# A change to a kernel

A Trainium2 kernel in Tile for eight cores. Each change is traced through the code before it is run; then its result is given, and at the end why.

## The inputs

From the reference program:

~~~python
D_MODEL = 2048
BATCH = 1
SEQ = 256
DEPTH = 2
N_A_LAYERS = DEPTH // 2
N_B_LAYERS = DEPTH - N_A_LAYERS
CONV_WIDTH = 31
N_HEADS = 16
HEAD_DIM = D_MODEL // N_HEADS
D_FF = -(-(8 * D_MODEL) // (3 * 256)) * 256
BRANCHES = ((128, 1), (512, 4), (2048, 16))
BLOCK = 128
RMS_EPS = 1e-6
LN_EPS = 1e-5
kernel_name = "yoco_conformer_dilated_alibi"
_drawn_inputs = setup_float32
def setup_float32(seed: int = 0) -> dict:
    key = jax.random.key(0)
    ks = jax.random.split(key, 24)
    D, F, W = D_MODEL, D_FF, CONV_WIDTH
    def dense(k, shape, fan_in):
        return jax.random.normal(k, shape, jnp.float32) * (fan_in ** -0.5)
    def gain(k, shape):
        return 1.0 + 0.02 * jax.random.normal(k, shape, jnp.float32)
    def bias(k, shape):
        return 0.02 * jax.random.normal(k, shape, jnp.float32)
    return {
        "x": jax.random.normal(ks[0], (BATCH, SEQ, D), jnp.float32),
        "a_norm_g": gain(ks[1], (N_A_LAYERS, D)),
        "conv_w1": dense(ks[2], (N_A_LAYERS, D, 2 * D), D),
        "conv_b1": bias(ks[3], (N_A_LAYERS, 2 * D)),
        "conv_dw": dense(ks[4], (N_A_LAYERS, W, D), W),
        "conv_dw_b": bias(ks[5], (N_A_LAYERS, D)),
        "conv_ln_g": gain(ks[6], (N_A_LAYERS, D)),
        "conv_ln_b": bias(ks[7], (N_A_LAYERS, D)),
        "conv_w2": dense(ks[8], (N_A_LAYERS, D, D), D),
        "conv_b2": bias(ks[9], (N_A_LAYERS, D)),
        "kv_norm_g": gain(ks[10], (D,)),
        "w_k": dense(ks[11], (D, D), D),
        "w_v": dense(ks[12], (D, D), D),
        "b_norm_g": gain(ks[13], (N_B_LAYERS, D)),
        "w_q": dense(ks[14], (N_B_LAYERS, D, D), D),
        "w_o": dense(ks[15], (N_B_LAYERS, D, D), D),
        "ffn_norm_g": gain(ks[16], (DEPTH, D)),
        "ffn_w_gate": dense(ks[17], (DEPTH, D, F), D),
        "ffn_w_up": dense(ks[18], (DEPTH, D, F), D),
        "ffn_w_down": dense(ks[19], (DEPTH, F, D), F),
        "final_norm_g": gain(ks[20], (D,)),
    }
def setup_float32(seed=0):
    import zlib
    import numpy as np
    out = dict(_drawn_inputs(seed))
    spreads = {}
    factors = {'a_norm_g': 3.868,
     'conv_b1': 3.753,
     'conv_ln_g': 3.528,
     'conv_ln_b': 4.124,
     'kv_norm_g': 7.289,
     'b_norm_g': 8.0,
     'ffn_norm_g': 3.105,
     'final_norm_g': 2.864}
    for name, (base, spread) in spreads.items():
        noise = np.random.default_rng([zlib.crc32(name.encode()), seed]).standard_normal(out[name].shape)
        drawn = base * np.exp(spread * noise) if base else spread * noise
        out[name] = __import__('jax').numpy.asarray(drawn.astype(out[name].dtype))
    for name, factor in factors.items():
        out[name] = (out[name] * factor).astype(out[name].dtype)
    return out
def setup_inputs():
    return {k: jnp.asarray(v).astype(jnp.bfloat16) for k, v in setup_float32(0).items()}
~~~

## The kernel

This version passes the check below. Parts that the changes do not touch are left out, as marked.

~~~python
import numpy as np
from concourse import mybir
import concourse.bass as bass
BF = mybir.dt.bfloat16
F16 = mybir.dt.float16
F32 = mybir.dt.float32
A = mybir.ActivationFunctionType
OP = mybir.AluOpType
AX = mybir.AxisListType
ET = mybir.EngineType
NC = 8
D = 2048
FF = 704
W = 31
WPS = (27, 25)
P = 128
CORES = ("core_a", "core_b", "hbm")
def input_shard_spec():
    last3 = (None, None, CORES)
    return {
        "conv_dw": last3,
        "conv_dw_b": (None, CORES),
# ... lines 23 to 35 left out
def _bias_table():
    q = np.arange(128, 256)[:, None]
    k = np.arange(256)[None, :]
    d = q - k
    mult = ((d <= 128).astype(np.float64) + (d % 4 == 0) + (d % 16 == 0)) * (d >= 0)
    lnm = np.log(np.maximum(mult, 1.0))
    out = np.zeros((8, 128, 2, 256), np.float32)
    for h in range(16):
        slope = 2.0 ** (-8.0 * (h + 1) / 16)
        out[h // 2, :, h % 2, :] = np.where(mult > 0, lnm - slope * d, -1e30)
    return out.reshape(8 * 128, 512)
def kernel(tc, ins, outs):
    nc = tc.nc
    V, S, T, G, SY = nc.vector, nc.scalar, nc.tensor, nc.gpsimd, nc.sync
# ... lines 50 to 65 left out
    with tc.sbuf_pool(name="sb", bufs=1) as pool, tc.psum_pool(name="ps", bufs=8) as pp:
        def sb(shape, dt, name, tag=None, bufs=None):
            kw = {}
            if tag:
                kw["tag"] = tag
            if bufs:
                kw["bufs"] = bufs
            return pool.tile(shape, dt, name=name, **kw)
        def bank(dt=F32):
            return pp.tile([P, 512] if dt == F32 else [P, 1024], dt, name="bank", tag="bank")
        def per_t(shape, dt, name):
            return [sb(shape, dt, f"{name}{t}") for t in range(2)]
# ... lines 78 to 91 left out
        with tc.collective(replica_groups=[list(range(8))], shared_outs=shared, sems=32) as cc, \
                tc.manual_schedule(engines={ET.PE, ET.DVE, ET.Activation, ET.Pool, ET.SP}):
            sem_i = [0]
            def send(dst, src, **pat):
                s = cc.sems[sem_i[0]]
                sem_i[0] += 1
                inc = cc.remote_dma_broadcast_einops(dst, src, remote_sem=s, **pat)
                cc.wait_inc(s, inc, acquire=[dst])
            wq_hist = []
            hold = [None]
            def after(ins_, other, why):
                tc.add_manual_dep(ins_, other.name,
                                  mybir.DependencyInfo(mybir.DependencyClass.Sync, mybir.DependencyReason.DATA),
                                  reason=why)
            deep = [3]
            rec = {}
            def wload(out, in_):
                depth = deep[0]
                ins_ = SY.dma_start(out=out, in_=in_).ins
                if hold[0] is not None:
                    after(ins_, hold[0], "leave the rings to the exchanges")
                    hold[0] = None
                if len(wq_hist) >= depth:
                    after(ins_, wq_hist[-depth], "keep the DMA rings shallow")
                wq_hist.append(ins_)
            warm = sb([P, 1], F32, "warm")
            V.memset(warm[:], 0.0)
            def table(func):
                S.activation(out=warm[:], in_=warm[:], func=func)
            x_sb = [sb([P, D], BF, f"x{t}", tag=f"xs{t}") for t in range(2)]
            k16 = sb([P, 496], F16, "k16")
            VR = [sb([P, P], BF, f"VR{i}") for i in range(5)]
            rows = {}
            pos = [0, 0, 0, 0, 0]
            def vload(eng, name, ap, n, which=0):
                rows[name] = (which, pos[which])
                eng.dma_start(out=VR[which][pos[which]:pos[which] + n, :], in_=ap)
                pos[which] += n
# ... lines 130 to 141 left out
            def late_loads():
                vload(G, "bg", ins["b_norm_g"].rearrange("o (k p) -> (o k) p", p=P), 16, 3)
                vload(G, "kvg", ins["kv_norm_g"].rearrange("(k p) -> k p", p=P), 16, 3)
            w1v = ins["conv_w1"][0].rearrange("(k p) f -> p k f", p=P)
            w1 = []
            def load_x(t):
                for hf in range(2):
                    (S if (t, hf) == (0, 1) else SY).dma_start(out=x_sb[t][:, 1024 * hf:1024 * hf + 1024],
                                 in_=ins["x"][0, t * P:(t + 1) * P, 1024 * hf:1024 * hf + 1024])
# ... lines 151 to 164 left out
            for c in range(2):
# ... lines 166 to 168 left out
                w2.append(w)
            def load_gu(l, g, depth, part=None):
                gv = ins["ffn_w_gate"][l].rearrange("(k p) f -> p k f", p=P)
                uv = ins["ffn_w_up"][l].rearrange("(k p) f -> p k f", p=P)
                c0, n, kk = ((0, 256, 4), (256, 448, 2))[g]
                deep[0] = depth
                halves = [sb([P, 8, 2 * n], BF, f"gu{l}_{g}{c}", tag=f"gu{g}{c}") for c in range(2)]
                todo = [(c, d, h) for c in range(2) for d in range(0, 8, kk) for h in range(2)]
                def some(m):
                    for c, d, h in todo[:m]:
                        ks = slice(8 * c + d, 8 * c + d + kk)
                        wload(halves[c][:, d:d + kk, h * n:(h + 1) * n], (gv, uv)[h][:, ks, c0:c0 + n])
                    del todo[:m]
                if part is None:
                    some(len(todo))
                    return halves
                some(part)
                return halves, some
            gu0a, more0 = load_gu(0, 0, 4, 4)
            gu = [gu0a, None]
            dn5 = sb([P, D], BF, "dn5")
# ... lines 190 to 194 left out
                def some(m):
                    for hf, k in todo[:m]:
                        lo = 64 if k == 5 else 0
                        r_ = k * P if k < 5 else FF - P
                        wload(w[k][lo:P, 1024 * hf:1024 * hf + 1024],
                              ins["ffn_w_down"][l, r_ + lo:r_ + P, 1024 * hf:1024 * hf + 1024])
                    del todo[:m]
# ... lines 202 to 215 left out
            def small(name, n=1):
                return sb([P, n], F32, name, tag=f"sm_{name}", bufs=2)
            def work(name, dt=F32, n=256, bufs=2):
                return sb([P, n], dt, name, tag=f"wk_{name}", bufs=bufs)
            def rsqrt(dst, src):
                n = src.shape[0]
                G.tensor_tensor(out=dst, in0=src, in1=mhalf[0:n, :], op=OP.pow)
            identb = sb([P, P], BF, "identb")
            V.tensor_copy(identb[:], ident16)
            VT = [None] * 5
            def vtrans(i):
                n = pos[i]
                vb = bank(BF)
                T.transpose(vb[:, 0:n], VR[i][0:n, :], identb[0:n, 0:n])
                VT[i] = sb([P, n], F32, f"VT{i}")
                V.tensor_copy(VT[i][:], vb[:, 0:n])
            def vec(name, i=0, n=1):
                w_, r_ = rows[name]
                return VT[w_][:, r_ + i:r_ + i + n]
# ... lines 235 to 242 left out
            def x_trans_pe(t, k0, k1):
                tb = bank(BF)
                for k in range(k1 - k0):
                    T.transpose(tb[:, k * P:(k + 1) * P], x_sb[t][:, (k0 + k) * P:(k0 + k + 1) * P], identb[:])
                return tb
            def x_trans(t, k0, k1, eng):
                x_trans_ev(t, k0, k1, eng, x_trans_pe(t, k0, k1))
            def x_trans_ev(t, k0, k1, eng, tb):
                n = k1 - k0
                if eng is V:
                    V.tensor_tensor(out=xgT[:, k0:k1, t * P:(t + 1) * P],
                                    in0=tb[:, 0:n * P].rearrange("p (k n) -> p k n", k=n),
                                    in1=vec("ag", k0, n).unsqueeze(2).to_broadcast([P, n, P]), op=OP.mult)
                else:
                    for k in range(n):
                        S.activation(out=xgT[:, k0 + k, t * P:(t + 1) * P], in_=tb[:, k * P:(k + 1) * P],
                                     func=A.Copy, scale=vec("ag", k0 + k))
            def warm_up(n):
                wz = bank()
                for i in range(n):
                    T.matmul(wz[:, 0:P], lhsT=oneb[:], rhs=oneb[:], start=True, stop=True)
            def x_sq(t):
                for hf in range(2):
                    S.activation(out=r7[t][:, 1024 * hf:1024 * hf + 1024].bitcast(BF), in_=x_sb[t][:, 1024 * hf:1024 * hf + 1024],
                                 func=A.Square, scale=float(D) ** -0.5, accum_out=ssx[t][:, hf:hf + 1])
            def x_ms(t):
                ms = small("ms")
                V.tensor_scalar(out=ms[:], in0=ssx[t][:, 0:1], scalar1=ssx[t][:, 1:2], scalar2=1e-6, op0=OP.add, op1=OP.add)
                dgx[t] = small("rs")
                rsqrt(dgx[t][:], ms[:])
            def x_dg(t):
                dg = work("dg", F16, P)
                V.tensor_scalar(out=dg[:], in0=ident16, scalar1=dgx[t][:], scalar2=None, op0=OP.mult)
                dgx[t] = dg
            def x_own(t):
                G.tensor_copy(xo[:, t, :], x_sb[t][:, bass.ds(pidg * 256, 256)])
            def x_rB(t):
                ps = bank()
                T.matmul(ps[:, 0:P], lhsT=oneb[:], rhs=dgx[t][:], start=True, stop=True)
                rB = sb([P, P], F32, "rB", tag="rB", bufs=2)
                S.activation(out=rB[:], in_=ps[:, 0:P], func=A.Copy)
                rBx[t] = rB
            def taps(eng, lst):
                for c, i in lst:
                    if eng is S:
                        S.activation(out=diag[:, c, i, :], in_=identb[:], func=A.Copy, scale=vec("dw", 2 * i + c))
                    else:
                        eng.tensor_scalar(out=diag[:, c, i, :], in0=identb[:], scalar1=vec("dw", 2 * i + c), scalar2=None, op0=OP.mult)
# ... lines 291 to 321 left out
            def conv_mm(t, cs=(0, 1)):
                if cs[0] == 0:
                    cps[t] = bank()
                    T.matmul(cps[t][:, 0:256], lhsT=oneb[0:1, :], rhs=dwb[:], start=True, stop=False, skip_group_check=True)
                pc = cps[t]
                n = WPS[t]
                for c in cs:
                    for i in range(n):
                        T.matmul(pc[:, c * P:(c + 1) * P], lhsT=ucv[:, c, t * P + i:t * P + i + P], rhs=diag[:, c, i, :],
                                 start=False, stop=False, skip_group_check=True)
            cv = {}
            def conv_dve(t, taps_):
                WP = WPS[t]
# ... lines 335 to 348 left out
            def conv_join(t):
                for c in range(2):
                    T.matmul(cps[t][:, c * P:(c + 1) * P], lhsT=cv["fin", t][:, c * P:(c + 1) * P], rhs=ident16,
                             start=False, stop=True, skip_group_check=True)
            def conv_stats(t):
                pc = cps[t]
                bs = sb([P, 6], F32, "bs", tag="bs", bufs=2)
                V.bn_stats(out=bs[:], in_=pc[:, 0:256])
                mv = small("mv", 2)
                V.bn_aggr(out=mv[:], in_=bs[:])
                mvi = V.scalar_tensor_tensor(out=mv[:, 1:2], in0=mv[:, 0:1], scalar=mv[:, 0:1], in1=mv[:, 1:2], op0=OP.mult, op1=OP.add)
                rec['mv', t] = mvi.ins
                send(r0[t][:], mv[:], repeat="R p f -> S p R f")
# ... lines 362 to 378 left out
            def ln_mm(t):
                zc, dl = lnp[t]
                tb = bank()
                for c in range(2):
                    T.matmul(tb[:, c * P:(c + 1) * P], lhsT=zc[:, c * P:(c + 1) * P], rhs=dl[:], start=True, stop=True)
                lnp[t] = tb
            def ln_b(t):
                tb = lnp[t]
                zs = work("zs", F16)
                for c in range(2):
                    rec['zs', t] = S.activation(out=zs[:, c * P:(c + 1) * P], in_=tb[:, c * P:(c + 1) * P], func=A.Silu,
                                 scale=vec("lng", c), bias=vec("lnb", c)).ins
                    if t == 0:
                        send(r1[t][:, :, c * P:(c + 1) * P], zs[:, c * P:(c + 1) * P], repeat="R p f -> S p R f")
                if t == 1:
                    send(r1[t][:], zs[:], repeat="R p f -> S p R f")
            hh = [[None, None] for _ in range(4)]
            def square(h32):
                sq = work("sq", BF)
                S.activation(out=sq[:], in_=h32, func=A.Square)
                return sq
            def stats(sq, dst):
                pst = bank()
                for c in range(2):
                    T.matmul(pst[:, 0:1], lhsT=sq[:, c * P:(c + 1) * P], rhs=invd[:], start=(c == 0), stop=(c == 1))
                sp = small("sp")
                V.tensor_scalar(out=sp[:], in0=pst[:, 0:1], scalar1=1e-6 / NC, scalar2=None, op0=OP.add)
                send(dst[:], sp[:], repeat="R p f -> S p R f")
# ... lines 407 to 433 left out
            def rstd_a(s_):
                s = small("st")
                V.tensor_reduce(out=s[:], in_=s_[:].rearrange("p r o -> p o r"), axis=AX.X, op=OP.add)
                rs = small("rs")
                rsqrt(rs[:], s[:])
                return rs
            def rstd_b(rs):
                dg = work("dg", F16, P)
                V.tensor_scalar(out=dg[:], in0=ident16, scalar1=rs[:], scalar2=None, op0=OP.mult)
                return dg
            def rstd_bcast(dg):
                ps = bank()
                T.matmul(ps[:, 0:P], lhsT=oneb[:], rhs=dg[:], start=True, stop=True)
                rB = sb([P, P], F32, "rB", tag="rB", bufs=2)
                S.activation(out=rB[:], in_=ps[:, 0:P], func=A.Copy)
                return rB
            def act_rhs(r, kt):
                return r[:, kt // 2, (kt % 2) * P:(kt % 2 + 1) * P]
            act = [None, None]
            last_mm = [None]
            GU = {"g0": (0, (0, 128)), "u0": (0, (256, 384)), "gx": (1, (256, 384)), "ux": (1, (640, 768)),
                  "g1": (1, (0, 128)), "u1": (1, (512,))}
            def gu_mm(r, wt, name, regs=(0, 1), ps=None, kts=range(16)):
                tl_, cols = GU[name]
                ps = ps or bank()
                for reg, col in enumerate(cols):
                    if reg not in regs:
                        continue
                    for kt in kts:
                        T.matmul(ps[:, reg * P:(reg + 1) * P], lhsT=wt[tl_][kt // 8][:, kt % 8, col:col + P],
                                 rhs=act_rhs(r, kt), start=(kt == 0), stop=(kt == 15), skip_group_check=True)
                return ps
            pair = [None, None]
            def gu_pair(r, wt, kts):
                if kts[0] == 0:
                    pair[:] = [bank(), bank()]
                for kt in kts:
                    for b_, name in enumerate(("gx", "ux")):
                        tl_, cols = GU[name]
                        for reg, col in enumerate(cols):
                            T.matmul(pair[b_][:, reg * P:(reg + 1) * P], lhsT=wt[tl_][kt // 8][:, kt % 8, col:col + P],
                                     rhs=act_rhs(r, kt), start=(kt == 0 and reg == 0), stop=(kt == 15), skip_group_check=True)
            gst = {}
            def both(rB):
                return rB[:].unsqueeze(1).to_broadcast([P, 2, P])
            def halves2(ap):
                return ap.rearrange("p (a n) -> p a n", a=2)
            def gu_ev(t, ps, name, rB):
                at = act[t]
                if name in ("g0", "g1", "gx"):
                    g = work("g")
                    s = work("s")
                    gst[t, name] = s
                    V.tensor_tensor(out=halves2(g[:]), in0=halves2(ps[:, 0:256]), in1=both(rB), op=OP.mult)
                    S.activation(out=s[:], in_=g[:], func=A.Tanh, scale=0.5)
                    if name == "gx":
                        w = work("w")
                        gst[t, "w"] = w
                        V.tensor_tensor(out=w[0:64, 0:P], in0=ps[64:128, P:2 * P], in1=rB[64:128, :], op=OP.mult)
                        V.scalar_tensor_tensor(out=s[64:128, P:2 * P], in0=s[0:64, P:2 * P], scalar=1.0, in1=g[0:64, P:2 * P],
                                               op0=OP.add, op1=OP.mult)
                        V.scalar_tensor_tensor(out=s[:, 0:P], in0=s[:, 0:P], scalar=1.0, in1=g[:, 0:P],
                                               op0=OP.add, op1=OP.mult)
                    else:
                        V.scalar_tensor_tensor(out=s[:], in0=s[:], scalar=1.0, in1=g[:], op0=OP.add, op1=OP.mult)
                elif name == "u0":
                    u = work("u")
                    V.tensor_tensor(out=halves2(u[:]), in0=halves2(ps[:, 0:256]), in1=both(rB), op=OP.mult)
                    V.scalar_tensor_tensor(out=at[:, 0:2 * P], in0=gst[t, "g0"][:], scalar=0.5, in1=u[:],
                                           op0=OP.mult, op1=OP.mult)
                elif name == "ux":
                    u = work("u")
                    w = gst[t, "w"]
                    s = gst[t, "gx"]
                    V.tensor_tensor(out=u[0:64, 0:P], in0=ps[64:128, 0:P], in1=rB[64:128, :], op=OP.mult)
                    V.tensor_tensor(out=u[64:128, 0:P], in0=ps[0:64, P:2 * P], in1=rB[0:64, :], op=OP.mult)
                    V.tensor_tensor(out=u[64:128, P:2 * P], in0=ps[64:128, P:2 * P], in1=rB[64:128, :], op=OP.mult)
                    V.tensor_tensor(out=w[64:128, P:2 * P], in0=ps[0:64, 0:P], in1=rB[0:64, :], op=OP.mult)
                    V.scalar_tensor_tensor(out=at[:, 4 * P:5 * P], in0=s[:, 0:P], scalar=0.5, in1=u[:, 0:P],
                                           op0=OP.mult, op1=OP.mult)
                    V.scalar_tensor_tensor(out=at[64:128, 5 * P:6 * P], in0=s[64:128, P:2 * P], scalar=0.5,
                                           in1=u[64:128, P:2 * P], op0=OP.mult, op1=OP.mult)
                else:
                    w = gst[t, "w"]
                    V.tensor_tensor(out=w[64:128, 0:P], in0=ps[0:64, 0:P], in1=rB[0:64, :], op=OP.mult)
                    V.tensor_tensor(out=w[0:64, P:2 * P], in0=ps[64:128, 0:P], in1=rB[64:128, :], op=OP.mult)
                    V.scalar_tensor_tensor(out=at[:, 2 * P:4 * P], in0=gst[t, "g1"][:], scalar=0.5, in1=w[:],
                                           op0=OP.mult, op1=OP.mult)
            def new_act(t):
                act[t] = sb([P, 6 * P], F16, "act", tag="act", bufs=2)
                G.memset(act[t][0:64, 5 * P:6 * P], 0.0)
            ev = [0]
            def evac(dst, src):
                ev[0] ^= 1
                if ev[0]:
                    rec['ev'] = V.tensor_copy(dst, src).ins
                else:
                    rec['ev'] = S.activation(out=dst, in_=src, func=A.Copy).ins
            dsrc = [None, None]
            kord = [(0, 1, 4, 5, 2, 3)]
            def dn0(t, w, bs=(0, 1, 2, 3), mid=None):
                if bs[0] == 0:
                    dsrc[t] = sb([P, 16 * P], F16, f"s3_{t}", tag=f"xs{t}")
                src = dsrc[t]
                pss = [bank() for b in bs]
                for kts in (kord[0][:4], kord[0][4:]):
                    for b, ps in zip(bs, pss):
                        for j in range(4):
                            ct = 4 * b + j
                            for kt in kts:
                                T.matmul(ps[:, j * P:(j + 1) * P], lhsT=w[kt][:, ct * P:(ct + 1) * P],
                                         rhs=act[t][:, kt * P:(kt + 1) * P], start=(kt == kord[0][0] and j == 0), stop=(kt == kord[0][5]),
                                         skip_group_check=True)
                        if mid and b == bs[0] and kts[0] == kord[0][0]:
                            mid()
                        if kts[-1] == kord[0][5]:
                            evac(src[:, b * 512:(b + 1) * 512], ps[:])
                if bs[-1] == 3:
                    send(r3[t][:], src[:].rearrange("p (s f) -> p s f", s=8), rearrange="R p S f -> S p R f")
            def reduce0(t):
                ps = bank()
                for R in range(8):
                    T.matmul(ps[:, 0:256], lhsT=ident16, rhs=r3[t][:, R, :], start=(R == 0), stop=(R == 7))
                h2 = hh[1][t]
                pay = work("pay", F16)
                V.tensor_tensor(out=h2[:], in0=ps[:, 0:256], in1=hh[1][t][:], op=OP.add)
                rec['p4', t] = V.tensor_copy(pay[:], h2[:]).ins
                send(r4[t][:], pay[:], repeat="R p f -> S p R f")
                hh[2][t] = h2
                return square(h2[:])
# ... lines 564 to 577 left out
            def fold_qkv(i, ks):
                w = wqkv[i]
                nm = "bg" if i < 2 else "kvg"
                for k in ks:
                    if k % 8 > 4:
                        S.activation(out=w[:, k, :].bitcast(F16), in_=w[:, k, :], func=A.Copy, scale=vec(nm, (i % 2) * 8 + k))
                        continue
                    V.tensor_scalar(out=w[:, k, :].bitcast(F16), in0=w[:, k, :], scalar1=vec(nm, (i % 2) * 8 + k),
                                    scalar2=None, op0=OP.mult)
# ... lines 587 to 589 left out
            def qk_mm(t, a):
                ps = bank()
                for c in range(2):
                    for kt in range(16):
                        w = wqkv[2 * a + kt // 8]
                        T.matmul(ps[:, c * P:(c + 1) * P], lhsT=w[:, kt % 8, c * P:(c + 1) * P].bitcast(F16),
                                 rhs=act_rhs(r4[t], kt), start=(kt == 0), stop=(kt == 15))
                return ps
            def qk_ev(t, a, ps, rB):
                dst = (qT, kT)[a]
                V.tensor_tensor(out=dst[:, :, t * P:(t + 1) * P], in0=ps[:, 0:256].rearrange("p (a n) -> p a n", a=2),
                                in1=rB[:].unsqueeze(1).to_broadcast([P, 2, P]), op=OP.mult)
            vps = [None, None]
            def v_mm(t, kts):
                if vps[t] is None:
                    vps[t] = bank()
                for kt in kts:
                    T.matmul(vps[t][:, 0:256], lhsT=act_rhs(r4[t], kt), rhs=wqkv[4 + kt // 8][:, kt % 8, :].bitcast(F16),
                             start=(kt == 0), stop=(kt == 15))
            def v_ev(t, rs):
                V.tensor_scalar(out=vv_[t][:], in0=vps[t][:, 0:256], scalar1=rs[:], scalar2=None, op0=OP.mult)
            def scores(t):
                nk = (t + 1) * P
                pss = []
                for h in range(2):
                    ps = bank()
                    T.matmul(ps[:, 0:nk], lhsT=qT[:, h, t * P:(t + 1) * P], rhs=kT[:, h, 0:nk], start=True, stop=True)
                    pss.append(ps)
                lg = sb([P, 2, 256], F32, "lg", tag="lg", bufs=1)
                pe = sb([P, 2, 256], F32, "pe", tag="pe", bufs=1)
                pn = sb([P, 2, 256], F16, "pn", tag="pn", bufs=2)
                nm = small("nm", 2)
                den = small("den", 2)
                rd = small("rd", 2)
                for h in range(2):
                    V.scalar_tensor_tensor(out=lg[:, h, 0:nk], in0=pss[h][:, 0:nk], scalar=float(P) ** -0.5,
                                           in1=btab[:, h, 256 - nk:256], op0=OP.mult, op1=OP.add)
                    V.tensor_reduce(out=nm[:, h:h + 1], in_=lg[:, h, 0:nk], axis=AX.X, op=OP.max, negate=True)
                    S.activation(out=pe[:, h, 0:nk], in_=lg[:, h, 0:nk], func=A.Exp, bias=nm[:, h:h + 1],
                                 accum_out=den[:, h:h + 1])
                for h in range(2):
                    V.reciprocal(out=rd[:, h:h + 1], in_=den[:, h:h + 1])
                    V.tensor_scalar(out=pn[:, h, 0:nk], in0=pe[:, h, 0:nk], scalar1=rd[:, h:h + 1], scalar2=None, op0=OP.mult)
                return pn
            pvt = [None, None]
            def pv_t(t, pn):
                tb = bank(F16)
                nb = t + 1
                for h in range(2):
                    for kb in range(nb):
                        T.transpose(tb[:, (h * nb + kb) * P:(h * nb + kb + 1) * P], pn[:, h, kb * P:(kb + 1) * P], ident16)
                pT = work("pT", F16, 512)
                S.activation(out=pT[:, 0:2 * nb * P], in_=tb[:, 0:2 * nb * P], func=A.Copy)
                pvt[t] = pT
            def pv(t):
                pT = pvt[t]
                nb = t + 1
                ps = bank()
                for h in range(2):
                    for kb in range(nb):
                        T.matmul(ps[:, h * P:(h + 1) * P], lhsT=vv_[kb][:, h * P:(h + 1) * P],
                                 rhs=pT[:, (h * nb + kb) * P:(h * nb + kb + 1) * P], start=(kb == 0), stop=(kb == nb - 1))
                at = work("att", F16)
                rec['att', t] = V.tensor_copy(at[:], ps[:, 0:256]).ins
                send(r5[t][:], at[:], repeat="R p f -> S p R f")
            def load_wo():
                w = sb([P, 16, 256], BF, "wo", tag="xgT")
                v = ins["w_o"][0].rearrange("(k p) f -> p k f", p=P)
                for c in range(4):
                    wload(w[:, 4 * c:4 * c + 4, :], v[:, 4 * c:4 * c + 4, :])
                return w
            wops = [None, None]
            def wo_mm(t, w, cs):
                if wops[t] is None:
                    wops[t] = bank()
                ps = wops[t]
                for c in cs:
                    for kt in range(16):
                        T.matmul(ps[:, c * P:(c + 1) * P], lhsT=w[:, kt, c * P:(c + 1) * P], rhs=act_rhs(r5[t], kt),
                                 start=(kt == 0), stop=(kt == 15))
            def wo_out(t):
                ps = wops[t]
                h3 = work("u")
                pay = work("pay", F16)
                V.tensor_tensor(out=h3[:], in0=ps[:, 0:256], in1=hh[2][t][:], op=OP.add)
                for c in range(2):
                    rec['p6', t] = V.tensor_scalar(out=pay[:, c * P:(c + 1) * P], in0=h3[:, c * P:(c + 1) * P],
                                                   scalar1=vec("fg", 2 + c), scalar2=None, op0=OP.mult).ins
                send(r6[t][:], pay[:], repeat="R p f -> S p R f")
                h3h = work("h3h", F16)
                V.tensor_copy(h3h[:], h3[:])
                return square(h3[:]), h3h
            def tok_res(t, h3h):
                tb = bank(F16)
                for c in range(2):
                    T.transpose(tb[:, c * P:(c + 1) * P], h3h[:, c * P:(c + 1) * P], ident16)
                h3t = work("h3t", F16)
                V.tensor_copy(h3t[:], tb[:, 0:256])
                send(r6b[t][:], h3t[:], rearrange="R (S t) c -> S (R t) c")
            def dn1_out(t, c0, n, src, ps):
                if c0 == 1792:
                    S.activation(out=src[:, c0:c0 + n], in_=ps[:, 0:n], func=A.Copy)
                elif t == 1 and c0 == 1536:
                    V.tensor_copy(src[:, c0:c0 + n], ps[:, 0:n])
                else:
                    evac(src[:, c0:c0 + n], ps[:, 0:n])
                if t == 1 and c0 in (512, 1536, 1792):
                    h_ = {512: slice(0, 1024), 1536: slice(1024, 1792), 1792: slice(1792, 2048)}[c0]
                    send(r7[t][:, h_], src[:, h_], rearrange="R (S t) c -> S (R t) c")
# ... lines 699 to 712 left out
                            if kts[-1] == kord[0][5]:
                                dn1_out(t, c0, n, src, ps)
                if t == 0 and bs[-1] == 3:
                    send(r7[t][:], src[:], rearrange="R (S t) c -> S (R t) c")
            fps = [None, None]
            frs = [None, None]
            def final_gain():
                ps = bank()
                T.matmul(ps[:, 0:256], lhsT=k16[0:8, 368:496], rhs=g8[:], start=True, stop=True)
                S.activation(out=gF[:], in_=ps[:, 0:256], func=A.Copy)
            def final_b(t, js):
                if js[0] == 0:
                    fps[t] = bank()
                    T.matmul(fps[t][:, 0:256], lhsT=ident16, rhs=r6b[t][:], start=True, stop=False, skip_group_check=True)
                ps = fps[t]
                for j in js:
                    T.matmul(ps[:, 0:256], lhsT=k16[:, 240 - 16 * j:368 - 16 * j], rhs=r7[t][:, 256 * j:256 * j + 256],
                             start=False, stop=(j == 7), skip_group_check=True)
                if js[-1] == 7:
                    ss = small("fss")
                    sj = work("fsj", BF)
                    S.activation(out=sj[:], in_=ps[:, 0:256], func=A.Square, accum_out=ss[:])
                    frs[t] = ss
            def final_c(t):
                p2 = bank()
                T.matmul(p2[:, 0:1], lhsT=k32[:], rhs=frs[t][:], start=True, stop=True)
                og = work("fog")
                V.tensor_tensor(out=og[:], in0=fps[t][:, 0:256], in1=gF[:], op=OP.mult)
                ms = small("fms")
                ob = work("fob", BF)
                if t == 1:
                    S.activation(out=ms[:], in_=p2[:, 0:1], func=A.Sqrt, bias=eps6[:])
                    rs = small("frs")
                    V.reciprocal(out=rs[:], in_=ms[:])
                    V.tensor_scalar(out=ob[:], in0=og[:], scalar1=rs[:], scalar2=None, op0=OP.mult)
                else:
                    V.tensor_scalar(out=ms[:], in0=p2[:, 0:1], scalar1=1e-6, scalar2=None, op0=OP.add)
                    rs = small("frs")
                    rsqrt(rs[:], ms[:])
                    V.tensor_scalar(out=ob[:], in0=og[:], scalar1=rs[:], scalar2=None, op0=OP.mult)
                if t == 0:
                    send(r8[t], ob[:], repeat="R (j t) c -> S (R t) (j c)", sizes={"j": 8})
                else:
                    for hf in range(4):
                        send(r8[t][:, 512 * hf:512 * hf + 512], ob[32 * hf:32 * hf + 32, :],
                             repeat="R (j t) c -> S (R t) (j c)", sizes={"j": 2})
            def store(t):
                for i, (c0, c1) in enumerate(((0, 2048),) if t == 0 else ((0, 512), (512, 1024), (1024, 1536), (1536, 2048))):
                    (SY, S)[i % 2].dma_start(out=out[0, t * P:(t + 1) * P, c0:c1], in_=r8[t][:, c0:c1])
            warm_up(26)
            tl = [(c, i) for c in range(2) for i in range(WPS[0])]
            x_sq(0)
            xt = [x_trans_pe(0, 0, 4)]
            vtrans(0)
            xt += [x_trans_pe(0, 4, 8), x_trans_pe(0, 8, 12), x_trans_pe(0, 12, 16)]
            x_trans_ev(0, 0, 4, V, xt[0])
            x_trans_ev(0, 4, 8, V, xt[1])
            x_ms(0)
            x_trans_ev(0, 8, 12, S, xt[2])
            x_trans_ev(0, 12, 16, V, xt[3])
            x_dg(0)
            vtrans(1)
            V.tensor_scalar(out=vec("dw", 0, 2 * W), in0=vec("dw", 0, 2 * W), scalar1=0.5, scalar2=None, op0=OP.mult)
            taps(V, tl[:4])
            w1_mm(0, [0, 1])
            vtrans(2)
            x_rB(0)
            b1gh = sb([P, 2], F32, "b1gh")
            taps(V, tl[4:11])
            taps(S, tl[20:24])
            w1_mm(0, [2])
            V.tensor_scalar(out=b1gh[:], in0=vec("b1g", 0, 2), scalar1=0.5, scalar2=None, op0=OP.mult)
            taps(V, tl[11:20])
            taps(S, tl[24:29])
            taps(G, tl[29:41])
            w1_mm(0, [3])
            glu(0)
            taps(S, tl[46:])
            taps(V, tl[41:46])
            conv_dve(0, range(WPS[0], W))
            x_own(0)
            x_own(1)
            x_trans(1, 0, 8, S)
            x_trans(1, 8, 16, V)
            conv_mm(0)
            conv_join(0)
            conv_stats(0)
            vtrans(4)
            x_sq(1)
            hold[0] = rec['mv', 0]
            more0(3)
            w1_mm(1, [0, 1])
            w1_mm(1, [2])
            ln_a(0)
            x_ms(1)
            ln_mm(0)
            x_dg(1)
            ln_b(0)
            hold[0] = rec['zs', 0]
            more0(1)
            gu[1], more1 = load_gu(0, 1, 4, 5)
            w1_mm(1, [3])
            x_rB(1)
            glu(1)
            warm_up(4)
            conv_dve(1, range(WPS[1], WPS[1] + 2))
            w2_mm(0, [0, 1])
            q0_ = w2_out(0)
            hold[0] = rec['p2', 0]
            more1(16)
            conv_dve(1, range(WPS[1] + 2, W))
            conv_mm(1, [0, 1])
            stats(q0_, s2[0])
            deep[0] = 4
            dn = load_dn(0)
            new_act(0)
            g0 = gu_mm(r2[0], gu, "g0", (0,))
            conv_join(1)
            conv_stats(1)
            gu_mm(r2[0], gu, "g0", (1,), g0)
            rs = rstd_a(s2[0])
            dg = rstd_b(rs)
            u0 = gu_mm(r2[0], gu, "u0")
            rB = rstd_bcast(dg)
            ln_a(1)
            gu_ev(0, g0, "g0", rB)
            gu_ev(0, u0, "u0", rB)
            gu_pair(r2[0], gu, range(8))
            ln_mm(1)
            ln_b(1)
            table(A.Exp)
            late_loads()
            G.memset(dn5[0:64, :], 0.0)
            gu_pair(r2[0], gu, range(8, 14))
            g1 = gu_mm(r2[0], gu, "g1", (0,), kts=range(8))
            gu_pair(r2[0], gu, range(14, 16))
            gu_ev(0, pair[0], "gx", rB)
            gu_ev(0, pair[1], "ux", rB)
            gu_mm(r2[0], gu, "g1", (0,), g1, range(8, 16))
            gu_mm(r2[0], gu, "g1", (1,), g1)
            gu_ev(0, g1, "g1", rB)
            w2_mm(1, [0, 1])
            q1_ = w2_out(1)
            load_qkv("k")
            load_qkv("q", (0,), (0,))
            u1 = gu_mm(r2[0], gu, "u1")
            gu_ev(0, u1, "u1", rB)
            new_act(1)
            dn0(0, dn, [0, 1], lambda: stats(q1_, s2[1]))
            rs = rstd_a(s2[1])
            dg = rstd_b(rs)
            gx = gu_mm(r2[1], gu, "gx", (0,))
            gu_mm(r2[1], gu, "gx", (1,), gx, range(8))
            kord[0] = (0, 1, 2, 3, 4, 5)
            dn0(0, dn, [2, 3])
            hold[0] = rec['ev']
            load_qkv("q", (0,), (1,))
            load_qkv("q", (1,))
            load_qkv("v", (0,))
            vtrans(3)
            fold_qkv(2, range(8))
            kord[0] = (4, 5, 2, 3, 0, 1)
            gu_mm(r2[1], gu, "gx", (1,), gx, range(8, 16))
            rB1 = rstd_bcast(dg)
            gu_ev(1, gx, "gx", rB1)
            ux = gu_mm(r2[1], gu, "ux")
            rq = reduce0(0)
            gu_ev(1, ux, "ux", rB1)
            fold_qkv(3, range(8))
            deep[0] = 3
            hold[0] = rec['p4', 0]
            load_qkv("v", (1,))
            btab = sb([P, 2, 256], F32, "btab_sb")
            SY.dma_start(out=btab[:].rearrange("p h k -> p (h k)"), in_=bt_d[bass.ds(pid * P, P), :])
            SY.dma_start(out=k16[:, 128:496], in_=c16_d[:, 128:496])
            SY.dma_start(out=k32[:], in_=c32_d[:, 128:256])
            gF = sb([P, 256], F32, "gF")
            g8 = sb([8, 256], BF, "g8")
            SY.dma_start(out=g8[:], in_=ins["final_norm_g"].rearrange("(j c) -> j c", j=8))
            wo = load_wo()
            g1 = gu_mm(r2[1], gu, "g1")
            stats(rq, s4[0])
            gu_ev(1, g1, "g1", rB1)
            u1 = gu_mm(r2[1], gu, "u1")
            gu_ev(1, u1, "u1", rB1)
            fold_qkv(0, range(8))
            fold_qkv(1, range(8))
            rs0 = rstd_a(s4[0])
            dg = rstd_b(rs0)
            fold_qkv(4, range(8))
            fold_qkv(5, range(8))
            g0 = gu_mm(r2[1], gu, "g0", (0,))
            pk = qk_mm(0, 1)
            pq = qk_mm(0, 0)
            rB = rstd_bcast(dg)
            qk_ev(0, 1, pk, rB)
            qk_ev(0, 0, pq, rB)
            v_mm(0, range(16))
            pn = scores(0)
            v_ev(0, rs0)
            gn11, more = load_gu(1, 1, 3, 7)
            gu_mm(r2[1], gu, "g0", (1,), g0)
            u0 = gu_mm(r2[1], gu, "u0", (0,))
            pv_t(0, pn)
            gu_ev(1, g0, "g0", rB1)
            gu_mm(r2[1], gu, "u0", (1,), u0)
            pv(0)
            hold[0] = rec['att', 0]
            more(4)
            gu_ev(1, u0, "u0", rB1)
            dn0(1, dn, [0, 1])
            wo_mm(0, wo, [0, 1])
            q0_, hr0 = wo_out(0)
            hold[0] = rec['p6', 0]
            more(5)
            gu = [load_gu(1, 0, 3), gn11]
            dn0(1, dn, [2])
            stats(q0_, s6[0])
            tok_res(0, hr0)
            dn0(1, dn, [3])
            deep[0] = 4
            dn = load_dn(1)
            new_act(0)
            rs = rstd_a(s6[0])
            dg = rstd_b(rs)
            gu_pair(r6[0], gu, range(13))
            rB = rstd_bcast(dg)
            rq = reduce0(1)
            g1 = gu_mm(r6[0], gu, "g1", (0,), kts=range(8))
            gu_pair(r6[0], gu, range(13, 16))
            gu_ev(0, pair[0], "gx", rB)
            gu_ev(0, pair[1], "ux", rB)
            gu_mm(r6[0], gu, "g1", (0,), g1, range(8, 16))
            gu_mm(r6[0], gu, "g1", (1,), g1)
            stats(rq, s4[1])
            gu_ev(0, g1, "g1", rB)
            u1 = gu_mm(r6[0], gu, "u1")
            gu_ev(0, u1, "u1", rB)
            rs1 = rstd_a(s4[1])
            dg = rstd_b(rs1)
            pk = qk_mm(1, 1)
            pq = qk_mm(1, 0)
            rB1 = rstd_bcast(dg)
            qk_ev(1, 1, pk, rB1)
            qk_ev(1, 0, pq, rB1)
            v_mm(1, range(16))
            pn = scores(1)
            v_ev(1, rs1)
            g0 = gu_mm(r6[0], gu, "g0")
            gu_ev(0, g0, "g0", rB)
            u0 = gu_mm(r6[0], gu, "u0", (0,))
            pv_t(1, pn)
            gu_mm(r6[0], gu, "u0", (1,), u0)
            pv(1)
            hold[0] = rec['att', 1]
            dn_more[0](1)
            gu_ev(0, u0, "u0", rB)
            new_act(1)
            dn1(0, dn, [0, 1])
            wo_mm(1, wo, [0, 1])
            q1_, hr1 = wo_out(1)
            dn1(0, dn, [2])
            stats(q1_, s6[1])
            tok_res(1, hr1)
            dn1(0, dn, [3])
            rs = rstd_a(s6[1])
            dg = rstd_b(rs)
            gx = gu_mm(r6[1], gu, "gx")
            rB = rstd_bcast(dg)
            gu_ev(1, gx, "gx", rB)
            ux = gu_mm(r6[1], gu, "ux")
            gu_ev(1, ux, "ux", rB)
            final_gain()
            final_b(0, range(8))
            g1 = gu_mm(r6[1], gu, "g1")
            gu_ev(1, g1, "g1", rB)
            u1 = gu_mm(r6[1], gu, "u1")
            final_c(0)
            store(0)
            gu_ev(1, u1, "u1", rB)
            g0 = gu_mm(r6[1], gu, "g0")
            gu_ev(1, g0, "g0", rB)
            table(A.Sqrt)
            u0 = gu_mm(r6[1], gu, "u0")
            gu_ev(1, u0, "u0", rB)
            dn1(1, dn)
            final_b(1, range(4))
            final_b(1, range(4, 7))
            final_b(1, range(7, 8))
            final_c(1)
            store(1)
~~~

## The check

Each version is built for the chip and then run in the instruction-level simulator with its race detector on. The run must end, and the outputs must be finite and agree with the reference within bounds. A version can fail by a data race, a semaphore race, a deadlock, NaN or inf, wrong values, a read of memory that it has not written, or a refusal by the build. The simulator fills memory that was never written with NaN and refuses most reads of bytes that still belong to an earlier tile. Tile gives a tile its slot at its first write; tiles of one tag take their slots in the order in which the code first writes them, while other ready work may be reordered; a deadlock over slots is found when the kernel is built.

## Change 1, to the kernel above

~~~diff
--- before.py
+++ after.py
@@ -910,7 +910,7 @@
             v_mm(0, range(16))
             pn = scores(0)
             v_ev(0, rs0)
-            gn11, more = load_gu(1, 1, 3, 7)
+            gn11, more = load_gu(1, 1, 3, 6)
             gu_mm(r2[1], gu, "g0", (1,), g0)
             u0 = gu_mm(r2[1], gu, "u0", (0,))
             pv_t(0, pn)
@@ -918,7 +918,7 @@
             gu_mm(r2[1], gu, "u0", (1,), u0)
             pv(0)
             hold[0] = rec['att', 0]
-            more(4)
+            more(5)
             gu_ev(1, u0, "u0", rB1)
             dn0(1, dn, [0, 1])
             wo_mm(0, wo, [0, 1])
~~~

### Trace

1. Hunk 1 changes `load_gu(1, 1, 3, 7)` to a part of 6. It touches the SP weight loads into the two tiles tagged `gu10` and `gu11`, shape [128, 8, 896] bf16. Hunk 2 changes `more(4)` to `more(5)`, which touches the same list of loads, just after `hold[0] = rec['att', 0]`. No new tile, bank, semaphore or shape appears.

2. Is every piece still loaded? For g = 1, `c0, n, kk` = 256, 448, 2. `todo` holds c in 2 × d in {0, 2, 4, 6} × h in 2 = 16 entries. Before the change the calls took 7, 4 and 5, which is 16. After it they take 6, 5 and the untouched later `more(5)`, again 16. `del todo[:m]` empties the list from the front, so the order is the same: entry 0 is (0,0,0), entry 6 is (0,6,0), entry 7 is (0,6,1), entry 8 is (1,0,0), entry 11 is (1,2,1), and entry 15 is (1,6,1). Only entry 6 crosses from the first call to the second. It writes `halves[0][:, 6:8, 0:448]` from gate rows ks = 6..7. Full coverage remains.

3. Do the readers come after entry 6? The first reader of the layer-1 tiles is `gu_pair(r6[0], gu, range(13))`, following `gu = [load_gu(1, 0, 3), gn11]`. Between the two places of entry 6 the matmuls are `gu_mm(r2[1], gu, "g0", (1,), g0)` and the two `u0` calls. There `gu` is still the layer-0 list, and `GU` puts g0 and u0 in tile 0, not in the `gu1` tags. Entry 6 is therefore traced before every read of its bytes, and the read-after-write dependency covers it.

4. Does the slot handover change? `gu10` and `gu11` have one slot each. The layer-0 owners were last read by gx, ux, g1 and u1; the last is `u1 = gu_mm(r2[1], gu, "u1")`, traced before `load_gu(1, 1, ...)`. `halves[0]` still gets its first write at entry 0 in the first call. `halves[1]` gets its first write at entry 8, in the second call both before and after. The first-write order in each tag is unchanged, and no release is waited for that lies later in the code.

5. What do the added waits become? `wload` gives the first load after the hold a Sync edge from `rec['att', 0]`, and `hold[0]` is then None. Formerly that load was entry 7, depending on `att` and on `wq_hist[-3]`, entry 4. It is now entry 6, depending on `att` and on entry 3. Entry 7 keeps its edge from entry 4 and is written after entry 6 on the SP queue. `deep[0]` stays 3 throughout, since only `load_gu` sets it here. The last call begins at entry 11 in both versions, so its `p6` hold lands on the same load.

6. Could `att` wait for entry 6, closing a cycle? `att` is `V.tensor_copy(at[:], ps[:, 0:256])`, fed by `pv(0)`: the values `vv_[0]`, the transposed `pn`, and the scores with `btab`. Those need `wqkv`, the r4 exchange and the `btab` DMA, all traced before the six loads. None reads `gn11`. DVE work between, such as `gu_ev(1, g0, ...)`, reads PSUM from layer-0 weights. SP may be stopped at entry 6 until `att`, but nothing feeding `att` is traced after entry 6. No cycle is found.

7. Does entry 6 passing `send(r5[0][:], at[:], ...)` matter? That is the only transfer in the stretch it crosses. The send reads `at` and writes r5; entry 6 writes a `gu10` slice, so the bytes are disjoint. `cc.sems[sem_i[0]]` advances only in `send`, so semaphore numbering is unchanged. The Trainium skill says DMAs from different issuers interleave on the same 16 engines, and that completion is established by the full semaphore count; no code here infers r5's arrival from a weight load, because `cc.wait_inc` has its own semaphore.

8. Left-out lines: `load_qkv` and `load_dn` are not shown. The calls around the change are unaltered and the total number of `wq_hist` entries is identical at `gu = [...]`.

9. Weighing: the riskiest new access is entry 6's write behind `att`. It is closed by `att` being independent of `gn11` and by the final `more(5)` preceding `gu_pair(r6[0], ...)`. The change shifts one load's timing, so a pass is forecast.

Verdict before the run: it passes the check (chance of passing: 96 in 100).

### Result

The version passed the check.

## Why change 1 passed

A near version read memory that it had not written, or went out of bounds:

~~~text
concourse.bass_interp.WorkerFailure: Worker process crashed during simulation: 1 (exit code 1), 2 (exit code 1), 3 (exit code 1), 4 (exit code 1), 5 (exit code 1), 6 (exit code 1), 7 (exit code 1), 8 (exit code 1)
Worker 1 raised RuntimeError: Attempt to read data for sbuf tensor gu1_11_1604 (id: 168) accessed memory that's potentially conflicting with
- gu0_11_611 (line 73, id: 91)
(The other workers' errors are in this exception's `raised`, and on stderr.)
~~~

From that version to this one:

~~~diff
--- before.py
+++ after.py
@@ -919,5 +919,5 @@
             pv(0)
             hold[0] = rec['att', 0]
-            more(4)
+            more(5)
             gu_ev(1, u0, "u0", rB1)
             dn0(1, dn, [0, 1])
~~~

The weak place is the count of loads. `load_gu(1, 1, ...)` builds `todo` from 2 values of `c`, 4 of `d` and 2 of `h`, which makes 16 loads. `some(m)` issues only the first `m` of those remaining, and nothing issues leftovers. The calls now take 6 + 5 + 5 = 16, against 7 + 4 + 5 = 16 before, so every piece is written. That arithmetic, in the code, decides the case.

The near version has `more(4)` after a part of 6: 6 + 4 + 5 = 15. The list is consumed from the front, so the missing load is the last, (1, 6, 1): the up weights `halves[1][:, 6:8, 448:896]`. That tile is named `gu1_11` and reuses the slot of `gu0_11` under tag `gu11`, exactly the pair in the message. The unwritten bytes still belonged to the layer-0 tile. The reader is likely `gu_pair(r6[0], gu, range(13, 16))` at kt 14: its second `gx` matmul reads columns 384:512, which already run into the missing half, and the `ux` matmuls at 640 and 768 lie wholly in it; the message does not name the instruction.

With `more(5)` all 16 loads are traced before `gu = [load_gu(1, 0, 3), gn11]` and its readers. The load that moves behind `hold[0] = rec['att', 0]`, (0, 6, 0), feeds nothing that `att` needs, so no cycle forms.

On a chip. No chip run of this version is shown, and a pass in the simulator leaves that open.

The trace in hindsight. The forecast was right. Step 2 decided it: 16 entries, with 6, 5 and 5 issued and the order kept; the near run shows what a total of 15 does. Steps 4 and 6 close the slot handover and the possible cycle.

Step 3 is false where it says "Between the two places of entry 6 the matmuls are" the `g0` and two `u0` calls: `pv(0)` also issues matmuls there, on `vv_[0]` and the transposed probabilities. They read no `gn11` bytes, so the finding stands. Step 8 overstates that `load_dn` is not shown: the inner `some` that loads `ffn_w_down` is printed, and nothing turned on the rest.

The pass settles the doubts over `att` and over slot reuse.

To carry over. When a change re-splits a list of loads issued in parts, sum the parts against the list's length and find the reader of the last entry; a short sum leaves the old tile's bytes in a reused slot.
